# Rescheduling of the first RMS norm's sum of squares and reciprocal inside the opening projection loop

A Trainium2 kernel in Tile, reviewed for correctness before it was run.

## The reference

~~~python
import jax, jax.numpy as jnp
from jax import lax
import numpy as np
D_MODEL = 2048
BATCH = 1
SEQ = 512
DEPTH = 2
EXPAND = 2
D_INNER = EXPAND * D_MODEL
CONV_K = 4
EPS = 1e-6
LRU_WIDTH = D_INNER // 2
LRU_BLOCKS = 16
LRU_BLOCK = LRU_WIDTH // LRU_BLOCKS
LRU_C = 8.0
MLSTM_WIDTH = D_INNER - LRU_WIDTH
MLSTM_HEADS = 4
MLSTM_DV = MLSTM_WIDTH // MLSTM_HEADS
MLSTM_DQK = MLSTM_DV // 2
MLSTM_CHUNK = 64
MLSTM_GATE_IN = MLSTM_HEADS * (2 * MLSTM_DQK + MLSTM_DV)
EVEN_IN = LRU_WIDTH + MLSTM_WIDTH + D_INNER
SSD_HEADDIM = 64
SSD_HEADS = D_INNER // SSD_HEADDIM
SSD_GROUPS = 8
SSD_HPG = SSD_HEADS // SSD_GROUPS
SSD_STATE = 128
SSD_CHUNK = 128
SSD_CONV_DIM = D_INNER + 2 * SSD_GROUPS * SSD_STATE
SSD_IN = D_INNER + SSD_CONV_DIM + SSD_HEADS
N_EVEN = (DEPTH + 1) // 2
N_ODD = DEPTH // 2
kernel_name = "hybrid_rglru_mlstm_ssd_trunk"
def rmsnorm(x, w):
    xf = x.astype(jnp.float32)
    y = xf * lax.rsqrt(jnp.mean(xf * xf, axis=-1, keepdims=True) + EPS)
    return (y * w.astype(jnp.float32)).astype(x.dtype)
def causal_conv(x, w, b):
    s = x.shape[1]
    xp = jnp.pad(x, ((0, 0), (CONV_K - 1, 0), (0, 0)))
    y = b + w[0] * xp[:, 0:s]
    for tap in range(1, CONV_K):
        y = y + w[tap] * xp[:, tap:tap + s]
    return y
def rglru(x, w_a, b_a, w_x, b_x, lam):
    bn, s, _ = x.shape
    xb = x.reshape(bn, s, LRU_BLOCKS, LRU_BLOCK)
    r = jax.nn.sigmoid((jnp.einsum('bsni,nij->bsnj', xb, w_a).reshape(bn, s, LRU_WIDTH) + b_a).astype(jnp.float32))
    i = jax.nn.sigmoid((jnp.einsum('bsni,nij->bsnj', xb, w_x).reshape(bn, s, LRU_WIDTH) + b_x).astype(jnp.float32))
    log_a = -LRU_C * r * jax.nn.softplus(-lam.astype(jnp.float32))
    a = jnp.exp(log_a)
    u = jnp.sqrt(-jnp.expm1(2.0 * log_a)) * (i * x.astype(jnp.float32))
    def combine(left, right):
        a1, b1 = left
        a2, b2 = right
        return a1 * a2, a2 * b1 + b2
    _, h = lax.associative_scan(combine, (a, u), axis=1)
    return h
def mlstm_chunkwise(q, k, v, ig, lf):
    bn, nh, s, _ = q.shape
    nc = s // MLSTM_CHUNK
    def chunks(t):
        return jnp.moveaxis(t.reshape(bn, nh, nc, MLSTM_CHUNK, *t.shape[3:]), 2, 0)
    causal = jnp.tril(jnp.ones((MLSTM_CHUNK, MLSTM_CHUNK), dtype=bool))
    def step(carry, inp):
        c_mat, n_vec, m = carry
        qc, kc, vc, ic, fc = inp
        g = jnp.cumsum(fc, axis=-1)
        dmat = jnp.where(causal, g[..., :, None] - g[..., None, :] + ic[..., None, :], -jnp.inf)
        m_inter = g + m[..., None]
        m_j = jnp.maximum(m_inter, jnp.max(dmat, axis=-1))
        sc = jnp.einsum('bhld,bhsd->bhls', qc, kc) * jnp.exp(dmat - m_j[..., None])
        inter = jnp.exp(m_inter - m_j)
        num = jnp.einsum('bhls,bhsv->bhlv', sc, vc) + inter[..., None] * jnp.einsum('bhvd,bhld->bhlv', c_mat, qc)
        den = jnp.sum(sc, axis=-1) + inter * jnp.einsum('bhd,bhld->bhl', n_vec, qc)
        h = num / jnp.maximum(jnp.abs(den), jnp.exp(-m_j))[..., None]
        g_tot = g[..., -1]
        w = g_tot[..., None] - g + ic
        m_new = jnp.maximum(g_tot + m, jnp.max(w, axis=-1))
        decay = jnp.exp(g_tot + m - m_new)
        ws = jnp.exp(w - m_new[..., None])
        c_mat = decay[..., None, None] * c_mat + jnp.einsum('bhs,bhsv,bhsd->bhvd', ws, vc, kc)
        n_vec = decay[..., None] * n_vec + jnp.einsum('bhs,bhsd->bhd', ws, kc)
        return (c_mat, n_vec, m_new), h
    init = (jnp.zeros((bn, nh, MLSTM_DV, MLSTM_DQK), jnp.float32),
            jnp.zeros((bn, nh, MLSTM_DQK), jnp.float32),
            jnp.zeros((bn, nh), jnp.float32))
    _, hs = lax.scan(step, init, (chunks(q), chunks(k), chunks(v), chunks(ig), chunks(lf)))
    return jnp.moveaxis(hs, 0, 2).reshape(bn, nh, s, MLSTM_DV)
def lru_mlstm_layer(x, w_in, conv_l_w, conv_l_b, lru_wa, lru_ba, lru_wx, lru_bx, lru_lam,
                    conv_m_w, conv_m_b, w_q, w_k, w_v, w_o, w_if, b_if, m_norm, w_out):
    bn, s, _ = x.shape
    u = x @ w_in
    x_l, x_m, z = jnp.split(u, [LRU_WIDTH, LRU_WIDTH + MLSTM_WIDTH], axis=-1)
    y_l = rglru(causal_conv(x_l, conv_l_w, conv_l_b), lru_wa, lru_ba, lru_wx, lru_bx, lru_lam)
    x_mc = jax.nn.silu(causal_conv(x_m, conv_m_w, conv_m_b))
    xm_h = x_m.reshape(bn, s, MLSTM_HEADS, MLSTM_DV)
    xmc_h = x_mc.reshape(bn, s, MLSTM_HEADS, MLSTM_DV)
    q = jnp.einsum('bshi,hij->bshj', xmc_h, w_q)
    k = jnp.einsum('bshi,hij->bshj', xmc_h, w_k) * (MLSTM_DQK ** -0.5)
    v = jnp.einsum('bshi,hij->bshj', xm_h, w_v)
    o = jax.nn.sigmoid(jnp.einsum('bshi,hij->bshj', xm_h, w_o).astype(jnp.float32))
    gin = jnp.concatenate([q.reshape(bn, s, -1), k.reshape(bn, s, -1), v.reshape(bn, s, -1)], axis=-1)
    gates = (gin @ w_if + b_if).astype(jnp.float32)
    ig = jnp.transpose(gates[..., :MLSTM_HEADS], (0, 2, 1))
    lf = jnp.transpose(jax.nn.log_sigmoid(gates[..., MLSTM_HEADS:]), (0, 2, 1))
    to_bhs = lambda t: jnp.transpose(t, (0, 2, 1, 3)).astype(jnp.float32)
    h = mlstm_chunkwise(to_bhs(q), to_bhs(k), to_bhs(v), ig, lf)
    h = rmsnorm(jnp.transpose(h, (0, 2, 1, 3)), m_norm)
    y_m = (o * h).reshape(bn, s, MLSTM_WIDTH)
    y = jnp.concatenate([y_l, y_m], axis=-1).astype(x.dtype) * jax.nn.silu(z)
    return y @ w_out
def ssd_scan(xh, dt, a, bm, cm):
    bn, s = xh.shape[:2]
    nc = s // SSD_CHUNK
    ch = lambda t: t.reshape(bn, nc, SSD_CHUNK, *t.shape[2:])
    xdt = ch(xh * dt[..., None])
    da_cs = jnp.cumsum(ch(dt * a), axis=2)
    bm, cm = ch(bm), ch(cm)
    causal = jnp.tril(jnp.ones((SSD_CHUNK, SSD_CHUNK), dtype=bool))
    da_t = jnp.moveaxis(da_cs, 2, -1)
    decay = jnp.exp(jnp.where(causal, da_t[..., :, None] - da_t[..., None, :], -jnp.inf))
    cb = jnp.einsum('bclgn,bcsgn->bcgls', cm, bm)
    y_diag = jnp.einsum('bcgls,bcgels,bcsgep->bclgep', cb, decay, xdt)
    decay_states = jnp.exp(da_cs[:, :, -1:] - da_cs)
    states = jnp.einsum('bclgn,bclge,bclgep->bcgepn', bm, decay_states, xdt)
    chunk_decay = jnp.exp(da_cs[:, :, -1])
    def step(st, inp):
        new_st, dc = inp
        return dc[..., None, None] * st + new_st, st
    init = jnp.zeros((bn, SSD_GROUPS, SSD_HPG, SSD_HEADDIM, SSD_STATE), jnp.float32)
    _, s_in = lax.scan(step, init, (jnp.moveaxis(states, 1, 0), jnp.moveaxis(chunk_decay, 1, 0)))
    s_in = jnp.moveaxis(s_in, 0, 1)
    y_off = jnp.einsum('bclgn,bcgepn,bclge->bclgep', cm, s_in, jnp.exp(da_cs))
    return (y_diag + y_off).reshape(bn, s, SSD_GROUPS, SSD_HPG, SSD_HEADDIM)
def ssd_layer(x, w_in, conv_w, conv_b, dt_bias, a_log, d_skip, gnorm, w_out):
    bn, s, _ = x.shape
    u = x @ w_in
    z, xbc, dt = jnp.split(u, [D_INNER, D_INNER + SSD_CONV_DIM], axis=-1)
    xbc = jax.nn.silu(causal_conv(xbc, conv_w, conv_b))
    xs, bm, cm = jnp.split(xbc, [D_INNER, D_INNER + SSD_GROUPS * SSD_STATE], axis=-1)
    dt = jax.nn.softplus(dt.astype(jnp.float32) + dt_bias.astype(jnp.float32))
    a = -jnp.exp(a_log.astype(jnp.float32)).reshape(SSD_GROUPS, SSD_HPG)
    xh = xs.astype(jnp.float32).reshape(bn, s, SSD_GROUPS, SSD_HPG, SSD_HEADDIM)
    y = ssd_scan(xh, dt.reshape(bn, s, SSD_GROUPS, SSD_HPG), a,
                 bm.astype(jnp.float32).reshape(bn, s, SSD_GROUPS, SSD_STATE),
                 cm.astype(jnp.float32).reshape(bn, s, SSD_GROUPS, SSD_STATE))
    y = y + d_skip.astype(jnp.float32).reshape(SSD_GROUPS, SSD_HPG, 1) * xh
    y = y.reshape(bn, s, D_INNER).astype(x.dtype) * jax.nn.silu(z)
    y = rmsnorm(y.reshape(bn, s, SSD_GROUPS, D_INNER // SSD_GROUPS),
                gnorm.reshape(SSD_GROUPS, D_INNER // SSD_GROUPS)).reshape(bn, s, D_INNER)
    return y @ w_out
def setup_inputs(seed: int = 0) -> dict:
    key = jax.random.key(seed)
    ks = iter(jax.random.split(key, 40))
    nrm = lambda shape, scale: jax.random.normal(next(ks), shape, jnp.float32) * scale
    uni = lambda shape, lo, hi: jax.random.uniform(next(ks), shape, jnp.float32, lo, hi)
    ne, no, h = N_EVEN, N_ODD, MLSTM_HEADS
    x = jax.random.normal(next(ks), (BATCH, SEQ, D_MODEL), jnp.float32)
    a0 = uni((ne, LRU_WIDTH), 0.9, 0.999) ** (1.0 / LRU_C)
    dt0 = jnp.exp(uni((no, SSD_HEADS), float(np.log(1e-3)), float(np.log(1e-1))))
    return {
        "x": x,
        "e_norm": 1.0 + nrm((ne, D_MODEL), 0.05),
        "e_w_in": nrm((ne, D_MODEL, EVEN_IN), D_MODEL ** -0.5),
        "e_conv_l_w": nrm((ne, CONV_K, LRU_WIDTH), 0.5),
        "e_conv_l_b": nrm((ne, LRU_WIDTH), 0.02),
        "e_lru_wa": nrm((ne, LRU_BLOCKS, LRU_BLOCK, LRU_BLOCK), LRU_BLOCK ** -0.5),
        "e_lru_ba": nrm((ne, LRU_WIDTH), 0.02),
        "e_lru_wx": nrm((ne, LRU_BLOCKS, LRU_BLOCK, LRU_BLOCK), LRU_BLOCK ** -0.5),
        "e_lru_bx": nrm((ne, LRU_WIDTH), 0.02),
        "e_lru_lam": jnp.log(a0) - jnp.log1p(-a0),
        "e_conv_m_w": nrm((ne, CONV_K, MLSTM_WIDTH), 0.5),
        "e_conv_m_b": nrm((ne, MLSTM_WIDTH), 0.02),
        "e_w_q": nrm((ne, h, MLSTM_DV, MLSTM_DQK), MLSTM_DV ** -0.5),
        "e_w_k": nrm((ne, h, MLSTM_DV, MLSTM_DQK), MLSTM_DV ** -0.5),
        "e_w_v": nrm((ne, h, MLSTM_DV, MLSTM_DV), MLSTM_DV ** -0.5),
        "e_w_o": nrm((ne, h, MLSTM_DV, MLSTM_DV), MLSTM_DV ** -0.5),
        "e_w_if": nrm((ne, MLSTM_GATE_IN, 2 * h), MLSTM_GATE_IN ** -0.5),
        "e_b_if": jnp.concatenate([nrm((ne, h), 0.1), uni((ne, h), 3.0, 6.0)], axis=-1),
        "e_m_norm": 1.0 + nrm((ne, h, MLSTM_DV), 0.05),
        "e_w_out": nrm((ne, D_INNER, D_MODEL), D_INNER ** -0.5),
        "o_norm": 1.0 + nrm((no, D_MODEL), 0.05),
        "o_w_in": nrm((no, D_MODEL, SSD_IN), D_MODEL ** -0.5),
        "o_conv_w": nrm((no, CONV_K, SSD_CONV_DIM), 0.5),
        "o_conv_b": nrm((no, SSD_CONV_DIM), 0.02),
        "o_dt_bias": dt0 + jnp.log(-jnp.expm1(-dt0)),
        "o_a_log": jnp.log(uni((no, SSD_HEADS), 1.0, 16.0)),
        "o_d_skip": 1.0 + nrm((no, SSD_HEADS), 0.1),
        "o_gnorm": 1.0 + nrm((no, D_INNER), 0.05),
        "o_w_out": nrm((no, D_INNER, D_MODEL), D_INNER ** -0.5),
        "final_norm": 1.0 + nrm((D_MODEL,), 0.05),
    }
def reference(x, e_norm, e_w_in, e_conv_l_w, e_conv_l_b, e_lru_wa, e_lru_ba, e_lru_wx, e_lru_bx,
              e_lru_lam, e_conv_m_w, e_conv_m_b, e_w_q, e_w_k, e_w_v, e_w_o, e_w_if, e_b_if,
              e_m_norm, e_w_out, o_norm, o_w_in, o_conv_w, o_conv_b, o_dt_bias, o_a_log,
              o_d_skip, o_gnorm, o_w_out, final_norm):
    for layer in range(DEPTH):
        j = layer // 2
        if layer % 2 == 0:
            x = x + lru_mlstm_layer(
                rmsnorm(x, e_norm[j]), e_w_in[j], e_conv_l_w[j], e_conv_l_b[j], e_lru_wa[j],
                e_lru_ba[j], e_lru_wx[j], e_lru_bx[j], e_lru_lam[j], e_conv_m_w[j], e_conv_m_b[j],
                e_w_q[j], e_w_k[j], e_w_v[j], e_w_o[j], e_w_if[j], e_b_if[j], e_m_norm[j],
                e_w_out[j]).astype(x.dtype)
        else:
            x = x + ssd_layer(
                rmsnorm(x, o_norm[j]), o_w_in[j], o_conv_w[j], o_conv_b[j], o_dt_bias[j],
                o_a_log[j], o_d_skip[j], o_gnorm[j], o_w_out[j]).astype(x.dtype)
    return rmsnorm(x, final_norm)
_drawn_inputs = setup_inputs
def setup_inputs(seed=0):
    import zlib
    import numpy as np
    out = dict(_drawn_inputs(seed))
    spreads = {}
    factors = {'e_lru_ba': 61.584,
     'e_lru_bx': 35.969,
     'e_conv_m_b': 7.497,
     'e_m_norm': 4.146,
     'o_conv_b': 2.949}
    for name, (base, spread) in spreads.items():
        noise = np.random.default_rng([zlib.crc32(name.encode()), seed]).standard_normal(out[name].shape)
        drawn = base * np.exp(spread * noise) if base else spread * noise
        out[name] = __import__('jax').numpy.asarray(drawn.astype(out[name].dtype))
    for name, factor in factors.items():
        out[name] = (out[name] * factor).astype(out[name].dtype)
    return out
~~~

## The kernel before

This version passed the check below.

~~~python
from contextlib import ExitStack
import numpy as np
import concourse.bass as bass
import concourse.tile as tile
from concourse import mybir
from concourse._compat import with_exitstack
F32 = mybir.dt.float32
F32R = mybir.dt.float32r
AF = mybir.ActivationFunctionType
ALU = mybir.AluOpType
PSUM = bass.MemoryType.PSUM
DRAM = bass.MemoryType.DRAM
P = 128
S = 512
D = 2048
KD = D // P
EPS = 1e-6
NH = 4
NG = 8
_W = [
    ("e_norm", 16),
    ("ident", 128), ("mask", 128), ("o_norm", 16), ("f_norm", 16),
    ("cl_w", 64), ("cl_b", 16), ("ba", 16), ("bx", 16), ("lam", 16),
    ("cm_w", 64), ("cm_b", 16), ("m_norm", 16), ("b_i", 1), ("b_f", 1),
    ("oc_w", 192), ("oc_b", 48), ("dskip", 32), ("gnorm", 32),
    ("dt_b", 1), ("a_log", 1), ("gsel", 36),
]
OFF = {}
_o = 0
for _n, _c in _W:
    OFF[_n] = (_o, _c)
    _o += _c
NPAR = _o
NRES = OFF["gsel"][0]
LAG = dict(P=6, rs=2, late=3, dtr=15, CB=5, xtr=6, st=4, yo=1, att_rs=4, vtr=2, aitr=12, num=7, pr=2)
VB = (2, 2)
WARM = 7
QS = [(6, 10)] * (NG - 1) + [(4, 6)]
@with_exitstack
def trunk(ctx, tc, x_t, par, w_in0, w_qkvo, w_lru, w_if, w_out0, w_in1, w_out1, out):
    nc = tc.nc
    v, sc, gp, pe = nc.vector, nc.scalar, nc.gpsimd, nc.tensor
    MUL, ADD, SUB, MAX, MIN = ALU.mult, ALU.add, ALU.subtract, ALU.max, ALU.min
    cst = ctx.enter_context(tc.tile_pool(name="cst", bufs=1))
    pmm = ctx.enter_context(tc.tile_pool(name="pmm", bufs=3, space=PSUM))
    pax = ctx.enter_context(tc.tile_pool(name="pax", bufs=4, space=PSUM))
    pon = ctx.enter_context(tc.tile_pool(name="pon", bufs=1, space=PSUM))
    dr = ctx.enter_context(tc.tile_pool(name="dr", bufs=1, space=DRAM))
    def dma(o, i):
        return nc.sync.dma_start(o, i)
    prm = cst.tile([P, NRES], F32, name="prm")
    def pc(name, j=0, n=1):
        o = OFF[name][0] + j
        return prm[:, o:o + n]
    ident = pc("ident", 0, 128)
    mask = pc("mask", 0, 128)
    eps = cst.tile([P, 1], F32, name="eps")
    v.memset(eps, EPS)
    nlam = pc("e_norm", 0, 16)
    aiT = cst.tile([P, 16], F32, name="aiT")
    na = pc("a_log")[0:64]
    dc = pc("b_i", 0, 2)[0:64]
    wp = ctx.enter_context(tc.tile_pool(name="wp", bufs=1))
    cst3 = ctx.enter_context(tc.tile_pool(name="cst3", bufs=1))
    r_bc = cst3.tile([P, S], F32, name="r_bc")
    acc_t = cst3.tile([P, KD, S], F32, name="acc")
    acc = [acc_t[:, k] for k in range(KD)]
    xh = [cst3.tile([P, S], F32R, name=f"xh{k}") for k in range(KD)]
    xl = [cst3.tile([P, S], F32R, name=f"xl{k}") for k in range(KD)]
    xpairs = list(zip(xh, xl))
    cst2 = ctx.enter_context(tc.tile_pool(name="cst2", bufs=1))
    ones_r = cst2.tile([P, P], F32R, name="ones_r")
    ones = ones_r.bitcast(F32)
    raws = [cst2.tile([P, S + 32], F32, name=f"raw{i}")[:, :S + 3] for i in range(2)]
    for t in raws:
        v.memset(t[:, 0:3], 0.0)
    raw_i = [0]
    def next_raw():
        raw_i[0] += 1
        return raws[raw_i[0] % len(raws)]
    gens = []
    def spawn(g):
        gens.append([0, g])
        step(gens[-1])
    def step(e):
        try:
            e[0] = next(e[1])
        except StopIteration:
            gens.remove(e)
    def tick():
        for e in list(gens):
            e[0] -= 1
            if e[0] <= 0:
                step(e)
    def drain():
        while gens:
            tick()
    last_hi = []
    def load_w(src, dsts=(None, None), ahead=3000):
        out = []
        with tc.high_priority(offset=ahead):
            n = src.shape[-1]
            raw = wp.tile([P, 1024], F32, tag="wraw", name="wraw", bufs=2)
            dma(raw[:, :n], src)
            for i in range(0, n, 512):
                m = min(512, n - i)
                if dsts[i // 512] is None:
                    hi = wp.tile([P, 512], F32R, tag="whi", name="whi", bufs=4)
                    lo = wp.tile([P, 512], F32R, tag="wlo", name="wlo", bufs=4)
                else:
                    hi, lo = dsts[i // 512]
                split(hi[:, :m], lo[:, :m], raw[:, i:i + m])
                out.append((hi, lo))
        return out
    def mm3(ps, w, mov, first, last):
        (wh, wl), (mh, ml) = w, mov
        pe.matmul(ps, wh, mh, start=first, stop=False)
        pe.matmul(ps, wh, ml, start=False, stop=False)
        pe.matmul(ps, wl, mh, start=False, stop=last)
    def chunk(ps, w, mov, k, n):
        hi, lo = w
        for kk in range(4):
            ks = slice(kk * P, (kk + 1) * P)
            mm3(ps, (hi[:, ks], lo[:, ks]), mov[k + kk], k + kk == 0, k + kk == n - 1)
    def proj(ps, w, mov):
        for c in range(2):
            ws = load_w(w[c])
            for i in range(2):
                chunk(ps, ws[i], mov, 8 * c + 4 * i, KD)
                if (c, i) != (1, 1):
                    tick()
    def split(hi, lo, src):
        last_hi[:] = [sc.copy(hi, src)]
        return v.tensor_tensor(lo, src, hi.bitcast(F32), op=SUB)
    def mmt(name="mm"):
        return pmm.tile([P, S], F32, tag="mm", name=name)
    def axt(name="ax"):
        return pax.tile([P, S], F32, tag="ax", name=name)
    def recip(dst, src, w=S):
        for o in range(0, w, P):
            v.reciprocal(dst[:, o:o + P], src[:, o:o + P])
    def rstd(dst, ssq, n):
        hi, lo = st("rh", F32R), st("rl", F32R)
        split(hi, lo, ssq)
        yield LAG["rs"]
        ps = axt("rs")
        pe.matmul(ps, ones_r, hi, start=True, stop=False)
        pe.matmul(ps, ones_r, lo, start=False, stop=True)
        tmp = st("std")
        sc.activation(tmp, ps, AF.Sqrt, bias=eps, scale=1.0 / n)
        recip(dst, tmp)
    def log1p(dst, e, t1, t2):
        v.tensor_scalar(t1, e, 2.0, None, op0=ADD)
        v.reciprocal(t1, t1)
        v.tensor_tensor(t1, e, t1, op=MUL)
        v.tensor_tensor(t2, t1, t1, op=MUL)
        v.tensor_scalar(dst, t2, 1.0 / 15, 1.0 / 13, op0=MUL, op1=ADD)
        for c in (11, 9, 7, 5, 3, 1):
            v.tensor_tensor(dst, dst, t2, op=MUL)
            v.tensor_scalar(dst, dst, 1.0 / c, None, op0=ADD)
        v.scalar_tensor_tensor(dst, t1, 2.0, dst, op0=MUL, op1=MUL)
    def softplus(dst, x, s, t0, t1, t2):
        v.scalar_tensor_tensor(t0, x, -1.0, x, op0=MUL, op1=MAX)
        sc.activation(t0, t0, AF.Exp, scale=-1.0)
        log1p(dst, t0, t1, t2)
        v.tensor_scalar(t0, x, s, 0.0, op0=MUL, op1=MAX)
        v.tensor_tensor(dst, dst, t0, op=ADD)
    def evac(o, a, b, op):
        with tc.high_priority(offset=1000):
            v.tensor_tensor(o, a, b, op=op)
    def conv(dst, raw, w, b):
        sc.activation(dst, raw[:, 3:3 + S], AF.Identity, bias=b, scale=w[:, 3:4])
        for i in range(3):
            v.scalar_tensor_tensor(dst, raw[:, i:i + S], w[:, i:i + 1], dst, op0=MUL, op1=ADD)
    def prenorm(k, norm):
        last_hi[:] = [sc.mul(xh[k], acc[k], pc(norm, k))]
        v.scalar_tensor_tensor(xl[k], acc[k], pc(norm, k), xh[k].bitcast(F32), op0=MUL, op1=SUB)
    def sumsq(src, first, ssq, sq, eng=gp):
        if first:
            sc.activation(ssq, src, AF.Square)
        else:
            sc.activation(sq, src, AF.Square)
            eng.tensor_tensor(ssq, ssq, sq, op=ADD)
    def outproj(w_out, g, ys, js, done=None):
        for j in js:
            if j % 2 == 0:
                ws = load_w(w_out[j // 2, g])
            ps = mmt("po")
            chunk(ps, ws[j % 2], ys, 0, 4)
            evac(acc[j], acc[j], ps, ADD)
            if done is not None:
                done(j)
            tick()
    qd = [dr.tile([2, P, S], F32, name=f"qd{h}") for h in range(NH)]
    kd = [dr.tile([2, P, S], F32, name=f"kd{h}") for h in range(NH)]
    vd = [dr.tile([P, 4, S], F32, name=f"vd{h}") for h in range(NH)]
    od = [dr.tile([4, P, S], F32, name=f"od{h}") for h in range(NH)]
    md = dr.tile([2 * NH, S], F32, name="md")
    pL0 = tc.tile_pool(name="L0", bufs=1)
    L0 = pL0.__enter__()
    sp = [L0, 6]
    def st(name="s", dt=F32):
        return sp[0].tile([P, S], dt, tag="s", name=name, bufs=sp[1])
    zero = st("zero")[:, :P]
    gp.memset(zero, 0.0)
    warm = axt("warm")
    n0 = OFF["ident"][0]
    sc.dma_start(acc_t[:, 0:1], x_t[:, 0:1])
    dma(prm[:, :n0], par[:, :n0])
    raw0 = [wp.tile([P, 1024], F32, tag="wraw", name="wraw", bufs=2) for _ in range(2)]
    for a, b in ((0, 256), (256, 512)):
        dma(raw0[0][:, a:b], w_in0[16, 0, :, a:b])
    dma(acc_t[:, 1:2], x_t[:, 1:2])
    dma(raw0[0][:, 512:], w_in0[16, 0, :, 512:])
    dma(acc_t[:, 2:3], x_t[:, 2:3])
    dma(raw0[1], w_in0[16, 1])
    dma(acc_t[:, 3:4], x_t[:, 3:4])
    dma(acc_t[:, 4:6], x_t[:, 4:6])
    for _ in range(WARM):
        pe.matmul(warm[:, :P], zero, zero, start=True, stop=True)
    sc.activation(aiT[:, 0:1], eps, AF.Square)
    ssq0 = [st("ssq0"), st("ssq0b")]
    def sq_x(k):
        sumsq(acc[k], k < 2, ssq0[k % 2], None if k < 2 else st("sq"), gp if k % 2 else v)
    ps01 = [mmt("xm"), mmt("xm"), mmt("xm"), axt("xm")]
    queue, la, lv = [], None, None
    for k in range(KD):
        if k % 2 == 0:
            if k >= 4:
                raw = wp.tile([P, 1024], F32, tag="wraw", name="wraw", bufs=2)
                dma(raw, w_in0[16 + k // 4, k // 2 % 2])
                if k + 2 < KD:
                    dma(acc_t[:, k + 2:k + 4], x_t[:, k + 2:k + 4])
                if k == 8:
                    dma(prm[:, n0:], par[:, n0:NRES])
            else:
                raw = raw0[k // 2]
        hi = wp.tile([P, 512], F32R, tag="whi", name="whi", bufs=4)
        lo = wp.tile([P, 512], F32R, tag="wlo", name="wlo", bufs=4)
        o = 512 * (k % 2)
        with ExitStack() as q:
            if k:
                q.enter_context(tc.issue_after(la.ins))
                q.enter_context(tc.issue_after(lv.ins))
            prenorm(k, "e_norm")
            if k == 0:
                for i in (0, 256):
                    lv = split(hi[:, i:i + 256], lo[:, i:i + 256], raw[:, i:i + 256])
            else:
                lv = split(hi, lo, raw[:, o:o + 512])
            la = last_hi[0]
            if k >= 4:
                sq_x(k - 4)
        for w, m in ((hi, xh), (hi, xl), (lo, xh)):
            for t in range(4):
                pe.matmul(ps01[t], w[:, t * P:(t + 1) * P], m[k], start=(k == 0 and w is hi and m is xh),
                          stop=(k == KD - 1 and w is lo))
        if k == KD - 4:
            v.tensor_scalar(ones_r, mask, 0.0, 1.0, op0=MUL, op1=ADD)
    for k in range(KD - 4, KD):
        sq_x(k)
    v.tensor_tensor(ssq0[0], ssq0[0], ssq0[1], op=ADD)
    spawn(rstd(r_bc, ssq0[0], D))
    drain()
    def yslot(name):
        return (PB.tile([P, S], F32R, tag="yh", name=name + "h", bufs=6),
                PB.tile([P, S], F32R, tag="yl", name=name + "l", bufs=6))
    def xslot(name):
        return (PA.tile([P, S], F32R, tag="yh", name=name + "h", bufs=8),
                PA.tile([P, S], F32R, tag="yl", name=name + "l", bufs=8))
    pA = tc.tile_pool(name="A", bufs=1)
    PA = pA.__enter__()
    wif = PA.tile([P, 32, 8], F32, name="wif")
    dma(wif, w_if)
    ps_g = pon.tile([P, S], F32, tag="on", name="ps_g")
    v.memset(ps_g, 0.0)
    gcount = [0]
    def gate_mm(kt, rhs):
        for i in range(4):
            pe.matmul(ps_g[32 * i:32 * i + 8, :], wif[:, kt[i]], rhs[i],
                      start=(gcount[0] == 0), stop=(gcount[0] == 7), tile_position=(0, 32 * i))
        gcount[0] += 1
    for h in range(NH):
        xm, xc = [], []
        for t in range(4):
            j = 4 * h + t
            if j > 3:
                ps = axt("xm") if j == 4 else mmt("xm")
                proj(ps, w_in0[16 + j], xpairs)
            else:
                ps = ps01[j]
            raw = next_raw()
            evac(raw[:, 3:], ps, r_bc, MUL)
            m = xslot("xm")
            split(m[0], m[1], raw[:, 3:])
            xm.append(m)
            a = st("ca")
            conv(a, raw, pc("cm_w", 4 * j, 4), pc("cm_b", j))
            s = st("cs")
            sc.activation(s, a, AF.Sigmoid)
            v.tensor_tensor(a, a, s, op=MUL)
            c = xslot("xc")
            split(c[0], c[1], a)
            xc.append(c)
            tick()
            if j == 0:
                softplus(nlam, pc("lam", 0, 16), -1.0, *[st("ln")[:, :16] for _ in range(3)])
                v.tensor_scalar(nlam, nlam, -8.0, None, op0=MUL)
        zm = []
        for t in range(4):
            j = 4 * h + t
            ps = mmt("zm")
            proj(ps, w_in0[48 + j], xpairs)
            z = PA.tile([P, S], F32, tag="zm", name="zm", bufs=4)
            evac(z, ps, r_bc, MUL)
            s = st("zs")
            sc.activation(s, z, AF.Sigmoid)
            v.scalar_tensor_tensor(z, z, pc("m_norm", j), s, op0=MUL, op1=MUL)
            zm.append(z)
            tick()
        def vgen(vt, h, t):
            yield LAG["vtr"]
            pt = axt("vtr")
            for s in range(4):
                pe.transpose(pt[:, s * P:(s + 1) * P], vt[:, s * P:(s + 1) * P], ident)
            vn = PA.tile([P, 4, P], F32, tag="vn", name="vn", bufs=2)
            sc.copy(vn.rearrange("p a b -> p (a b)"), pt)
            dma(vd[h][:, :, t * P:(t + 1) * P], vn)
        def ggen(kt, rhs):
            yield 2
            gate_mm(kt, rhs)
        vts = []
        for t in range(4):
            if t % 2 == 0:
                ws = load_w(w_qkvo[h, 2 + t // 2])
            ps = mmt("v")
            chunk(ps, ws[t % 2], xm, 0, 4)
            vt = PA.tile([P, S], F32, tag="vt", name="vt", bufs=5)
            sc.copy(vt, ps)
            vts.append(vt)
            spawn(vgen(vt, h, t))
            tick()
        spawn(ggen([16 + 4 * h + t for t in range(4)], vts))
        for t in range(4):
            if t % 2 == 0:
                ws = load_w(w_qkvo[h, 4 + t // 2])
            ps = mmt("o")
            chunk(ps, ws[t % 2], xm, 0, 4)
            s = st("os")
            sc.activation(s, ps, AF.Sigmoid)
            v.tensor_tensor(zm[t], zm[t], s, op=MUL)
            dma(od[h][t], zm[t])
            tick()
        qk = []
        for t in range(4):
            if t % 2 == 0:
                ws = load_w(w_qkvo[h, 0 + t // 2])
            ps = mmt("qk")
            chunk(ps, ws[t % 2], xc, 0, 4)
            q = PA.tile([P, S], F32, tag="qk", name="qk", bufs=4)
            if t < 2:
                sc.copy(q, ps)
                dma(qd[h][t], q)
            else:
                sc.activation(q, ps, AF.Copy, scale=1.0 / 16)
                dma(kd[h][t - 2], q)
            qk.append(q)
            tick()
        spawn(ggen([2 * h, 2 * h + 1, 8 + 2 * h, 9 + 2 * h], qk))
    ready = []
    def gates():
        gsel = st("gsel")[:, :NPAR - NRES]
        dma(gsel, par[:, NRES:])
        g_s = st("gs")
        sc.copy(g_s, ps_g)
        yield 1
        pg = axt("pg")
        pe.matmul(pg[0:36], gsel, g_s, start=True, stop=True)
        g_i, g_f, g_t0, g_t1, g_t2 = [st(f"g{i}")[0:4] for i in range(5)]
        g_G = st("gG")[0:4]
        v.tensor_scalar(g_i, pg[0:4], pc("b_i")[0:4], None, op0=ADD)
        sc.copy(g_f, pg[32:36])
        v.tensor_scalar(g_f, g_f, pc("b_f")[0:4], None, op0=ADD)
        softplus(g_G, g_f, -1.0, g_t0, g_t1, g_t2)
        for c in range(4):
            cs = slice(c * P, (c + 1) * P)
            v.tensor_tensor_scan(g_t0[:, cs], ones[0:4], g_G[:, cs],
                                 0.0 if c == 0 else g_t0[:, c * P - 1:c * P], op0=MUL, op1=ADD)
        v.tensor_tensor(g_i, g_i, g_t0, op=ADD)
        v.tensor_tensor_scan(g_t1, g_i, g_i, 0.0, op0=MAX, op1=MAX)
        v.tensor_tensor(g_t2, g_t0, g_t1, op=SUB)
        sc.activation(g_t2, g_t2, AF.Exp)
        dma(md[0:NH], g_t1)
        dma(md[NH:2 * NH], g_t2)
        ready.append(True)
        yield LAG["aitr"]
        pt = axt("aitr")
        for s in range(4):
            pe.transpose(pt[:, 4 * s:4 * s + 4], g_i[:, s * P:(s + 1) * P], ident[0:4, 0:4])
        sc.copy(aiT, pt[:, 0:16])
        ready.append(True)
    def lru_tile(j, out_y):
        ps = mmt("xl")
        proj(ps, w_in0[j], xpairs)
        raw = next_raw()
        evac(raw[:, 3:], ps, r_bc, MUL)
        xc = PB.tile([P, S], F32, tag="xc", name="xc", bufs=1)
        conv(xc, raw, pc("cl_w", 4 * j, 4), pc("cl_b", j))
        ch = PB.tile([P, S], F32R, tag="ch", name="ch", bufs=1)
        cl = PB.tile([P, S], F32R, tag="cl", name="cl", bufs=1)
        split(ch, cl, xc)
        tick()
        psz = mmt("zl")
        proj(psz, w_in0[32 + j], xpairs)
        z = PB.tile([P, S], F32, tag="z", name="z", bufs=1)
        evac(z, psz, r_bc, MUL)
        spawn(lru_gates(j, xc, ch, cl, z, out_y))
        tick()
    def lru_gates(j, xc, ch, cl, z, out_y):
        yield LAG["pr"]
        (wh, wl), = load_w(w_lru[j])
        pr, pi = axt("pr"), axt("pi")
        for b, pg in ((0, pr), (1, pi)):
            ws = slice(b * P, (b + 1) * P)
            mm3(pg, (wh[:, ws], wl[:, ws]), (ch, cl), True, True)
        r = st("r")
        i = st("i")
        s = st("zs")
        sc.activation(r, pr, AF.Sigmoid, bias=pc("ba", j))
        sc.activation(i, pi, AF.Sigmoid, bias=pc("bx", j))
        sc.activation(s, z, AF.Sigmoid)
        v.tensor_tensor(z, z, s, op=MUL)
        v.tensor_tensor(i, i, xc, op=MUL)
        v.tensor_scalar(r, r, nlam[:, j:j + 1], None, op0=MUL)
        a = st("a")
        sc.activation(a, r, AF.Exp)
        sc.activation(r, r, AF.Tanh, scale=-1.0)
        a2 = st("a2")
        sc.activation(a2, a, AF.Square)
        v.scalar_tensor_tensor(r, a2, 1.0, r, op0=ADD, op1=MUL)
        sc.activation(r, r, AF.Sqrt)
        v.tensor_tensor(i, i, r, op=MUL)
        v.tensor_tensor_scan(r, a, i, 0.0, op0=MUL, op1=ADD)
        v.tensor_tensor(r, r, z, op=MUL)
        y = yslot("yl")
        split(y[0], y[1], r)
        out_y.append(y)
    def attention(h, yl, out_y):
        def at(name):
            return PB.tile([P, S], F32, tag="at", name=name, bufs=6)
        q = [at("q") for _ in range(2)]
        k = [at("k") for _ in range(2)]
        for t in range(2):
            dma(q[t], qd[h][t])
            dma(k[t], kd[h][t])
        while not ready:
            yield 1
        M, em = at("M"), at("em")
        dma(M, md[h].partition_broadcast(P))
        dma(em, md[NH + h].partition_broadcast(P))
        yield LAG["P"]
        while len(ready) < 2:
            yield 1
        pt = []
        for j in range(4):
            n = S - j * P
            if j < 3:
                p = st("Pt")[:, :n]
            else:
                p = PB.tile([P, n], F32, tag="P3", name="Pt", bufs=1)
            v.tensor_scalar(p, M[:, j * P:], aiT[:, 4 * j + h:4 * j + h + 1], 0.0, op0=SUB, op1=MAX)
            sc.activation(p, p, AF.Exp, scale=-1.0)
            gp.tensor_tensor(p[:, :P], p[:, :P], mask, op=MUL)
            ps = axt("S")
            for t in range(2):
                pe.matmul(ps[:, :n], k[t][:, j * P:(j + 1) * P], q[t][:, j * P:],
                          start=(t == 0), stop=(t == 1))
            v.tensor_tensor(p, p, ps[:, :n], op=MUL)
            if j < 3:
                ph = PB.tile([P, n], F32R, tag=f"Ph{j}", name="Ph", bufs=1)
                pl = PB.tile([P, n], F32R, tag=f"Pl{j}", name="Pl", bufs=1)
                split(ph, pl, p)
                p = (ph, pl)
            pt.append(p)
            if j == 1:
                yield 1
        hs = []
        def load_v(t):
            V = PB.tile([P, 4, P], F32, tag="V", name="V", bufs=VB[0])
            dma(V, vd[h][:, :, t * P:(t + 1) * P])
            vh = PB.tile([P, 3 * P], F32R, tag="vh", name="vh", bufs=VB[1])
            vl = PB.tile([P, 3 * P], F32R, tag="vl", name="vl", bufs=VB[1])
            split(vh, vl, V[:, 0:3].rearrange("p a b -> p (a b)"))
            return V, vh, vl
        vt = load_v(0)
        yield LAG["num"]
        for t in range(4):
            V, vh, vl = vt
            pn = axt("num")
            for j in range(3):
                js = slice(j * P, (j + 1) * P)
                mm3(pn[:, j * P:], (vh[:, js], vl[:, js]), pt[j], j == 0, False)
            pe.matmul(pn[:, 3 * P:], V[:, 3], pt[3], start=False, stop=True)
            if t == 0:
                pd = axt("den")
                for j in range(3):
                    pe.matmul(pd[:, j * P:], ones_r, pt[j][0], start=(j == 0), stop=False)
                    pe.matmul(pd[:, j * P:], ones_r, pt[j][1], start=False, stop=False)
                pe.matmul(pd[:, 3 * P:], ones, pt[3], start=False, stop=True)
                ad = st("ad")
                sc.activation(ad, pd, AF.Abs)
                v.tensor_tensor(em, em, ad, op=MAX)
                recip(em, em)
                ssq = st("ssq")
            if t < 3:
                vt = load_v(t + 1)
            hh = at("h")
            v.tensor_tensor(hh, pn, em, op=MUL)
            hs.append(hh)
            sumsq(hh, t == 0, ssq, None if t == 0 else st("sq"))
            yield 2
        yield LAG["att_rs"]
        yield from rstd(ssq, ssq, S)
        while len(yl) < 4:
            yield 1
        for t in range(4):
            og = PB.tile([P, S], F32, tag="og", name="og", bufs=1)
            dma(og, od[h][t])
            v.tensor_tensor(og, og, ssq, op=MUL)
            v.tensor_tensor(hs[t], hs[t], og, op=MUL)
            y = yslot("ym") if h < NH - 1 else xpairs[t]
            split(y[0], y[1], hs[t])
            out_y.append(y)
    drain()
    pA.__exit__(None, None, None)
    pB = tc.tile_pool(name="B", bufs=1)
    PB = pB.__enter__()
    spawn(gates())
    pend = None
    for g in range(4):
        yl, ym = [], []
        spawn(attention(g, yl, ym))
        for t in range(4):
            lru_tile(4 * g + t, yl)
            if t < 2 and pend is not None:
                assert len(pend[t]) == 4
                outproj(w_out0, 4 * t + g - 1, pend[t], range(KD if t == 0 or g < 3 else 8))
        pend = (yl, ym)
        if g == 2:
            ym2 = ym
    outproj(w_out0, 6, ym2, range(8, KD))
    while len(ym) < 4:
        tick()
    outproj(w_out0, 7, ym, range(KD))
    assert len(yl) == 4
    ssq1 = st("ssq1")
    def last(j):
        prenorm(j, "o_norm")
        sumsq(acc[j], j == 0, ssq1, None if j == 0 else st("sq"))
    outproj(w_out0, 3, yl, range(KD), done=last)
    dad = dr.tile([64, S], F32, name="dad")
    ed = dr.tile([64, S], F32, name="ed")
    dcd = dr.tile([64, 2], F32, name="dcd")
    ps = mmt("dt")
    proj(ps, w_in1[80], xpairs)
    spawn(rstd(r_bc, ssq1, D))
    drain()
    pB.__exit__(None, None, None)
    pL0.__exit__(None, None, None)
    L1 = ctx.enter_context(tc.tile_pool(name="L1", bufs=1))
    sp[0], sp[1] = L1, 5
    def lt(tag, bufs=1, shape=(P, S), dt=F32):
        return L1.tile(list(shape), dt, tag=tag, name=tag, bufs=bufs)
    dasT, dtT, dwT = [lt(n, shape=(P, 4, 64)) for n in ("dasT", "dtT", "dwT")]
    dcb = lt("dcb", shape=(P, 64, 2))
    def dtgen():
        d0, dt, t0, t1, t2 = [lt("xs", 5)[0:64] for _ in range(5)]
        v.tensor_tensor(d0, ps[0:64], r_bc[0:64], op=MUL)
        v.tensor_scalar(d0, d0, pc("dt_b")[0:64], None, op0=ADD)
        softplus(dt, d0, 1.0, t0, t1, t2)
        sc.activation(na, pc("a_log")[0:64], AF.Exp)
        v.tensor_scalar(na, na, -1.0, None, op0=MUL)
        v.tensor_scalar(t0, dt, na, None, op0=MUL)
        for c in range(4):
            cs = slice(c * P, (c + 1) * P)
            v.tensor_tensor_scan(d0[:, cs], ones[0:64], t0[:, cs], 0.0, op0=MUL, op1=ADD)
            sc.activation(t1[:, cs], d0[:, cs], AF.Exp, scale=-1.0, bias=d0[:, (c + 1) * P - 1:(c + 1) * P])
        dma(dad, d0)
        sc.activation(t2, d0, AF.Exp)
        dma(ed, t2)
        v.tensor_copy(dc, t2.rearrange("p (c l) -> p c l", l=P)[:, 1:3, P - 1])
        dma(dcd, dc)
        dma(dcb.rearrange("p a b -> p (a b)"), dcd.rearrange("a b -> (a b)").partition_broadcast(P))
        v.tensor_tensor(t1, t1, dt, op=MUL)
        yield LAG["dtr"]
        for src, dst in ((d0, dasT), (dt, dtT), (t1, dwT)):
            pt = axt("dtr")
            for c in range(4):
                pe.transpose(pt[:, c * 64:(c + 1) * 64], src[:, c * P:(c + 1) * P], ident[0:64, 0:64])
            sc.copy(dst.rearrange("p a b -> p (a b)"), pt[:, 0:256])
        ready.append(True)
    def yslot1(name):
        return lt("yh", 6, dt=F32R), lt("yl", 6, dt=F32R)
    def xbc(j, dst):
        ps = mmt("xbc")
        proj(ps, w_in1[32 + j], xpairs)
        raw = next_raw()
        evac(raw[:, 3:], ps, r_bc, MUL)
        conv(dst, raw, pc("oc_w", 4 * j, 4), pc("oc_b", j))
        s = st("xs")
        sc.activation(s, dst, AF.Sigmoid)
        v.tensor_tensor(dst, dst, s, op=MUL)
    def bcgen(G):
        Bt, Ct = G["Bt"], G["Ct"]
        CB, Bn = lt("CB", shape=(P, 4, P)), lt("Bn", shape=(P, 3 * P))
        G["CB"], G["Bn"] = CB, Bn
        yield LAG["CB"]
        ps = axt("CB")
        for c in range(4):
            cs = slice(c * P, (c + 1) * P)
            pe.matmul(ps[:, cs], Bt[:, cs], Ct[:, cs], start=True, stop=True)
        v.tensor_tensor(CB, ps.rearrange("p (c l) -> p c l", l=P),
                        mask.unsqueeze(1).to_broadcast([P, 4, P]), op=MUL)
        ps = axt("Btr")
        for c in range(3):
            cs = slice(c * P, (c + 1) * P)
            pe.transpose(ps[:, cs], Bt[:, cs], ident)
        sc.copy(Bn, ps[:, :3 * P])
        G["bc"] = True
    def pair(G, t, xs):
        Ct, CB, Bn = G["Ct"], G["CB"], G["Bn"]
        j = 4 * G["g"] + t
        h0 = 2 * j
        pts = []
        dabs = []
        for e in range(2):
            dab = lt("dab", 2)
            dma(dab, dad[h0 + e].partition_broadcast(P))
            dabs.append(dab)
        E = lt("E", 1)
        dma(E[0:64], ed[h0].partition_broadcast(64))
        dma(E[64:128], ed[h0 + 1].partition_broadcast(64))
        yield LAG["xtr"]
        assert G["bc"] and len(ready) == 3
        ps = axt("xtr")
        for c in range(4):
            cs = slice(c * P, (c + 1) * P)
            pe.transpose(ps[:, cs], xs[:, cs], ident)
        p4 = ps.rearrange("p (c h d) -> p c h d", h=2, d=64)
        xdt = lt("xdt", 2, (P, 4, P))
        xw = lt("xw", 2, (P, 3, P))
        v.tensor_tensor(xw.rearrange("p c (h d) -> p c h d", d=64), p4[:, 0:3],
                        dwT[:, 0:3, h0:h0 + 2].unsqueeze(3).to_broadcast([P, 3, 2, 64]), op=MUL)
        v.tensor_tensor(xdt.rearrange("p c (h d) -> p c h d", d=64), p4,
                        dtT[:, :, h0:h0 + 2].unsqueeze(3).to_broadcast([P, 4, 2, 64]), op=MUL)
        for e in range(2):
            pt = lt("Pt", 2, (P, 4, P))
            for c in range(4):
                v.tensor_scalar(pt[:, c], dabs[e][:, c * P:(c + 1) * P], dasT[:, c, h0 + e:h0 + e + 1], 0.0,
                                op0=SUB, op1=MIN)
            sc.activation(pt, pt, AF.Exp)
            v.tensor_tensor(pt, pt, CB, op=MUL)
            pts.append(pt)
        yield LAG["st"]
        pst = axt("st")
        for c in range(3):
            cs = slice(c * P, (c + 1) * P)
            pe.matmul(pst[:, cs], Bn[:, cs], xw[:, c], start=True, stop=True)
        Sx = lt("Sx", 1, (P, 3, P))
        sc.copy(Sx[:, 0], pst[:, 0:P])
        for c in (1, 2):
            v.tensor_tensor(Sx[:, c].rearrange("p (h d) -> p h d", d=64),
                            Sx[:, c - 1].rearrange("p (h d) -> p h d", d=64),
                            dcb[:, h0:h0 + 2, c - 1].unsqueeze(2).to_broadcast([P, 2, 64]), op=MUL)
            v.tensor_tensor(Sx[:, c], Sx[:, c], pst[:, c * P:(c + 1) * P], op=ADD)
        pd = axt("yd")
        for c in range(4):
            for e in range(2):
                pe.matmul(pd[e * 64:(e + 1) * 64, c * P:(c + 1) * P], xdt[:, c, e * 64:(e + 1) * 64],
                          pts[e][:, c], start=True, stop=True)
        v.scalar_tensor_tensor(xs, xs, pc("dskip", j), pd, op0=MUL, op1=ADD)
        yield LAG["yo"]
        po = axt("yo")
        for c in range(1, 4):
            cs = slice(c * P, (c + 1) * P)
            pe.matmul(po[:, cs], Sx[:, c - 1], Ct[:, cs], start=True, stop=True)
        v.tensor_tensor(E[:, P:], E[:, P:], po[:, P:], op=MUL)
        v.tensor_tensor(xs[:, P:], xs[:, P:], E[:, P:], op=ADD)
        G["y"][t] = xs
    def ztile(G, t):
        j = 4 * G["g"] + t
        ps = mmt("z")
        proj(ps, w_in1[j], xpairs)
        z = lt("z", 1)
        evac(z, ps, r_bc, MUL)
        s = st("zs")
        sc.activation(s, z, AF.Sigmoid)
        v.tensor_tensor(z, z, s, op=MUL)
        def fin():
            while G["y"][t] is None:
                yield 1
            y = G["y"][t]
            v.tensor_tensor(y, y, z, op=MUL)
            if t == 0:
                G["ssq"] = lt("ssq")
            sumsq(y, t == 0, G["ssq"], None if t == 0 else st("sq"))
            G["n"] += 1
        spawn(fin())
    def late(G):
        while G["n"] < 4:
            yield 1
        yield LAG["late"] if G["g"] < NG - 1 else 1
        ssq = G["ssq"]
        yield from rstd(ssq, ssq, S)
        for t in range(4):
            y = G["y"][t]
            v.scalar_tensor_tensor(y, y, pc("gnorm", 4 * G["g"] + t), ssq, op0=MUL, op1=MUL)
            if G["g"] == NG - 1 and t >= 2:
                p = xpairs[KD - 4 + t]
            else:
                p = yslot1("y")
            split(p[0], p[1], y)
            G["out"].append(p)
    spawn(dtgen())
    prev = None
    for g in range(NG):
        G = dict(g=g, bc=False, y=[None] * 4, n=0, out=[])
        G["Bt"], G["Ct"] = lt("Bt"), lt("Ct")
        xbc(32 + g, G["Bt"])
        tick()
        xbc(40 + g, G["Ct"])
        spawn(bcgen(G))
        tick()
        def q(lo, hi):
            if prev is not None and hi > lo:
                assert len(prev["out"]) == 4
                outproj(w_out1, prev["g"], prev["out"], range(lo, hi))
        for t in range(4):
            xs = lt("xs", 5)
            xbc(4 * g + t, xs)
            spawn(pair(G, t, xs))
            tick()
            if t == 1:
                q(0, QS[g][0])
        for t in range(4):
            ztile(G, t)
            tick()
            if t == 1:
                q(*QS[g])
        spawn(late(G))
        q(QS[g][1], KD)
        prev = G
    drain()
    wl = []
    for j in range(0, KD, 2):
        wl += load_w(w_out1[j // 2, NG - 1], (xpairs[j], xpairs[j + 1]) if j < KD - 2 else (None, None))
    H = S // 2
    for hf in range(2):
        hs = slice(hf * H, (hf + 1) * H)
        ssq = st("ssq2")[:, :H]
        for j in range(KD):
            pst = mmt("po")
            for kk in range(4):
                ks = slice(kk * P, (kk + 1) * P)
                y = prev["out"][kk]
                mm3(pst[:, :H], (wl[j][0][:, ks], wl[j][1][:, ks]), (y[0][:, hs], y[1][:, hs]), kk == 0, kk == 3)
            a = acc[j][:, hs]
            evac(a, a, pst[:, :H], ADD)
            if j < KD - 1:
                sumsq(a, j == 0, ssq, None if j == 0 else st("sq")[:, :H])
            else:
                sq = st("sq")[:, :H]
                sc.activation(sq, a, AF.Square)
            sc.mul(a, a, pc("f_norm", j))
        r = r_bc[:, hs]
        ps = axt("rs")
        pe.matmul(ps[:, :H], ones, ssq, start=True, stop=False)
        pe.matmul(ps[:, :H], ones, sq, start=False, stop=True)
        std = st("std")[:, :H]
        sc.activation(std, ps[:, :H], AF.Sqrt, bias=eps, scale=1.0 / D)
        recip(r, std, H)
        done = 0
        for j in range(KD):
            a = acc[j][:, hs]
            (gp if j in (1, 4, 7, 10, 13) else v).tensor_tensor(a, a, r, op=MUL)
            if j in (3, 7, 11, 13, 15):
                dma(out[hf, :, done:j + 1], acc_t[:, done:j + 1, hs])
                done = j + 1
def _cm(vec):
    return np.ascontiguousarray(vec.reshape(-1, P).T)
def _wpack(w):
    k, n = w.shape
    return np.ascontiguousarray(
        w.reshape(k // 1024, 8, P, n // P, P).transpose(3, 0, 2, 1, 4)).reshape(n // P, k // 1024, P, 1024)
def _wpair(w):
    k, n = w.shape
    return np.ascontiguousarray(
        w.reshape(k // 512, 4, P, n // 256, 2, P).transpose(3, 0, 2, 4, 1, 5)).reshape(n // 256, k // 512, P, 1024)
def _kfirst(w):
    q = w[16:20].reshape(4, 2, P, 4, 2, P).transpose(1, 3, 2, 4, 0, 5)
    w[16:20] = q.reshape(4, 2, P, 1024)
    return w
def _taps(w):
    t, c = w.shape
    return np.ascontiguousarray(w.reshape(t, c // P, P).transpose(2, 1, 0)).reshape(P, -1)
def _col(vec, at=0):
    o = np.zeros((P, 1), np.float32)
    o[at:at + vec.shape[0], 0] = vec
    return o
def _pack(i):
    i = {k: np.asarray(a) for k, a in i.items()}
    gsel = np.zeros((P, 36), np.float32)
    for b in range(4):
        for c in range(2 * NH):
            gsel[32 * b + c, c if c < NH else 32 + c - NH] = 1.0
    par = {
        "ident": np.eye(P, dtype=np.float32),
        "mask": np.triu(np.ones((P, P), np.float32)),
        "gsel": gsel,
        "e_norm": _cm(i["e_norm"][0]), "o_norm": _cm(i["o_norm"][0]), "f_norm": _cm(i["final_norm"]),
        "cl_w": _taps(i["e_conv_l_w"][0]), "cl_b": _cm(i["e_conv_l_b"][0]),
        "ba": _cm(i["e_lru_ba"][0]), "bx": _cm(i["e_lru_bx"][0]), "lam": _cm(i["e_lru_lam"][0]),
        "cm_w": _taps(i["e_conv_m_w"][0]), "cm_b": _cm(i["e_conv_m_b"][0]),
        "m_norm": _cm(i["e_m_norm"][0].reshape(-1)),
        "b_i": _col(i["e_b_if"][0, :NH]), "b_f": _col(i["e_b_if"][0, NH:]),
        "oc_w": _taps(i["o_conv_w"][0]), "oc_b": _cm(i["o_conv_b"][0]),
        "dskip": _cm(np.repeat(i["o_d_skip"][0], 64)), "gnorm": _cm(i["o_gnorm"][0]),
        "dt_b": _col(i["o_dt_bias"][0]), "a_log": _col(i["o_a_log"][0]),
    }
    par = np.concatenate([par[n] for n, _ in _W], axis=1)
    w_if = i["e_w_if"][0].reshape(32, P, 2 * NH).transpose(1, 0, 2)
    qkvo = np.stack([
        np.concatenate([_wpair(i[n][0, h])[:, 0] for n in ("e_w_q", "e_w_k", "e_w_v", "e_w_o")])
        for h in range(NH)])
    w1 = i["o_w_in"][0]
    w1 = np.concatenate([w1, np.zeros((D, 64), np.float32)], axis=1)
    return {
        "x_t": np.ascontiguousarray(i["x"][0].T.reshape(KD, P, S).transpose(1, 0, 2)),
        "par": np.ascontiguousarray(par),
        "w_in0": _kfirst(_wpack(i["e_w_in"][0])),
        "w_qkvo": np.ascontiguousarray(qkvo),
        "w_lru": np.concatenate([i["e_lru_wa"][0], i["e_lru_wx"][0]], axis=2),
        "w_if": np.ascontiguousarray(w_if),
        "w_out0": _wpair(i["e_w_out"][0]),
        "w_in1": _wpack(w1),
        "w_out1": _wpair(i["o_w_out"][0]),
    }
def kernel(**inputs):
    import concourse.bacc as bacc
    from concourse.bass_utils import run_bass_kernel_spmd
    packed = _pack(inputs)
    nc = bacc.Bacc("TRN2", target_bir_lowering=False, num_devices=1)
    arrays, args = {}, []
    for name, a in packed.items():
        arrays[f"in_{name}_dram"] = a
        args.append(nc.dram_tensor(f"in_{name}_dram", a.shape, F32, kind="ExternalInput").ap())
    args.append(nc.dram_tensor("out_0_dram", (2, P, KD, S // 2), F32, kind="ExternalOutput").ap())
    with tile.TileContext(nc) as tc:
        trunk(tc, *args)
    r = run_bass_kernel_spmd(nc, [arrays], core_ids=[0])
    o = r.results[0]["out_0_dram"]
    return np.ascontiguousarray(o.transpose(0, 3, 2, 1)).reshape(1, S, D)
~~~

## The change

The opening loop streams `x_t` and the first four mLSTM weight tiles while accumulating four projections k-first, and it also gathers the squares of x for the first RMS norm. The change processes two squares per trip from k = 4 on instead of one. The sum is then complete by k = 12, and the ones-matmul, square root and reciprocal for `r_bc` run under the last four trips' matmuls. The tail after the loop disappears, so the first evacuations find `r_bc` ready.

~~~diff
--- before.py
+++ after.py
@@ -222,9 +222,9 @@
     ssq0 = [st("ssq0"), st("ssq0b")]
     def sq_x(k):
         sumsq(acc[k], k < 2, ssq0[k % 2], None if k < 2 else st("sq"), gp if k % 2 else v)
     ps01 = [mmt("xm"), mmt("xm"), mmt("xm"), axt("xm")]
-    queue, la, lv = [], None, None
+    la = lv = None
     for k in range(KD):
         if k % 2 == 0:
             if k >= 4:
                 raw = wp.tile([P, 1024], F32, tag="wraw", name="wraw", bufs=2)
@@ -248,21 +248,20 @@
                     lv = split(hi[:, i:i + 256], lo[:, i:i + 256], raw[:, i:i + 256])
             else:
                 lv = split(hi, lo, raw[:, o:o + 512])
             la = last_hi[0]
-            if k >= 4:
-                sq_x(k - 4)
+            if 4 <= k < 12:
+                sq_x(2 * k - 8)
+                sq_x(2 * k - 7)
         for w, m in ((hi, xh), (hi, xl), (lo, xh)):
             for t in range(4):
                 pe.matmul(ps01[t], w[:, t * P:(t + 1) * P], m[k], start=(k == 0 and w is hi and m is xh),
                           stop=(k == KD - 1 and w is lo))
-        if k == KD - 4:
+        if k == 12:
             v.tensor_scalar(ones_r, mask, 0.0, 1.0, op0=MUL, op1=ADD)
-    for k in range(KD - 4, KD):
-        sq_x(k)
-    v.tensor_tensor(ssq0[0], ssq0[0], ssq0[1], op=ADD)
-    spawn(rstd(r_bc, ssq0[0], D))
-    drain()
+            v.tensor_tensor(ssq0[0], ssq0[0], ssq0[1], op=ADD)
+            spawn(rstd(r_bc, ssq0[0], D))
+            drain()
     def yslot(name):
         return (PB.tile([P, S], F32R, tag="yh", name=name + "h", bufs=6),
                 PB.tile([P, S], F32R, tag="yl", name=name + "l", bufs=6))
     def xslot(name):
~~~

## The check

The check is the build for the chip, then a run in the instruction-level simulator with its race detector on. The run must end, and the outputs must be finite and agree with the reference within bounds. The ways it can end:

A. it passes
B. a data race: two accesses to the same memory (SBUF, PSUM or DRAM) that nothing orders, a PSUM bank conflict among them
C. a semaphore race: a wait that different increments can meet, or an increment or clear that is not ordered with a wait and can change what the wait sees
D. deadlock or hang: instructions wait on each other for ever, whether the build finds the cycle, the simulator stops, or the run times out
E. NaN or inf turns up in an output or on the way
F. wrong values: finite, but they differ from the reference by more than the check allows
G. a read of memory that was never written or still holds another tile's data, or an access out of bounds
H. the build refuses the kernel: no space, an operand or instruction that the hardware rules do not allow, or a check of the builder such as low-precision accumulation
I. the chip stops the program with an error

## The review, before the run

**Who writes `acc` and who reads it.** This is the riskiest point, because the squares were brought forward while the loads stayed where they were. Before the loop, DMAs fill `acc_t` columns 0, 1, 2, 3 and `4:6`. Inside the loop, on even k ≥ 4, `dma(acc_t[:, k + 2:k + 4], x_t[:, k + 2:k + 4])` loads two more columns. The reads are now `sq_x(2 * k - 8)` and `sq_x(2 * k - 7)`. Trip by trip:

- k=4 reads 0,1, k=5 reads 2,3 and k=6 reads 4,5. All were loaded before the loop.
- k=7 reads 6,7, loaded at k=4.
- k=8 reads 8,9, loaded at k=6.
- k=9 reads 10,11, loaded at k=8.
- k=10 reads 12,13, loaded at the top of k=10 itself.
- k=11 reads 14,15. Their load is `acc_t[:, 14:16]`, issued at k=12.

The reader advances two columns per trip and the loader two columns per two trips. The reader overtakes the loader on its last trip.

Tile derives dependencies from the order in which the code issues instructions. At k=11 no write of columns 14 and 15 exists, so the Square gets no wait for one. The k=12 DMA instead gets a write-after-read dependency on the Square. The wrong order is therefore enforced, which makes this neither a race nor a deadlock.

The earlier code read `k - 4`, so columns 14 and 15 were squared only after the loop.

**What those bytes hold.** `acc_t` is one `bufs=1` tile in `cst3`, and the pools opened before it are still open. No earlier tile owned its bytes, and no other line writes columns 14 and 15 before k=12. The simulator has NaN there. `sc.activation(sq, src, AF.Square)` reads it, and the NaN goes to `ssq0[0]` and `ssq0[1]`, through the ones matmul to `r_bc`, and into every evacuation that multiplies by `r_bc`. The tile itself was already written in other columns, so slot allocation gives no objection.

**`xh`, `xl` and the projections.** `prenorm(k)` reads `acc[k]`. Columns 14 and 15 are used at k=14 and 15, after the k=12 load. Safe.

**`ones_r`.** It is written at k == 12, the same trip as before, from `mask`, which is loaded at k=8. The `rstd` matmuls come later in program order. Safe.

**Two-way sum.** Even columns go to `ssq0[0]` on Vector and odd ones to `ssq0[1]` on GpSimd. The initialising squares (k < 2) both occur at trip 4. The combining add at k=12 follows all sixteen. Counts are right.

**PSUM.** `rstd` takes an `axt` bank while `ps01` is still accumulating. `ps01` holds three `pmm` banks and one of four `pax` banks, and `warm` held another. A free bank remains, so `start=True` on `rs` cannot clear the written bits of an open projection group.

**Slots of tag "s".** There are six: `zero` (dead after the warm-up), `ssq0`, `ssq0b`, and rotating `sq`, `rh`, `rl`, `std`. Each short-lived tile has a reader already issued. No cycle is visible.

**`issue_after`.** The extra squares take edges to the previous trip's `la` and `lv`, which never wait on them. Safe.

**Generators.** Only `rstd` is in `gens` at k=12, and `drain()` finishes it there. The removed `queue` has no remaining user in the function.

**Place of least trust:** `sq_x(2 * k - 8)` / `sq_x(2 * k - 7)` at k=11, against the load at k=12. The remaining doubt is whether the simulator reports an unwritten read or the NaN that it yields. The root fault is the unwritten read.

A 2%, B 2%, C 1%, D 2%, E 32%, F 2%, G 57%, H 1%, I 1%.

Forecast: G

## The result

The version read memory that it had not written, or went out of bounds.

~~~text
RuntimeError: Attempt to read data for sbuf tensor acc_80 (id: 10) accessed memory that's uninitialized
~~~

## The repair

A later version passed the same check. Against the failing version:

~~~diff
--- before.py
+++ after.py
@@ -229,8 +229,8 @@
             if k >= 4:
                 raw = wp.tile([P, 1024], F32, tag="wraw", name="wraw", bufs=2)
                 dma(raw, w_in0[16 + k // 4, k // 2 % 2])
-                if k + 2 < KD:
-                    dma(acc_t[:, k + 2:k + 4], x_t[:, k + 2:k + 4])
+                for i in {4: (6,), 6: (8, 10), 8: (12,), 10: (14,)}.get(k, ()):
+                    dma(acc_t[:, i:i + 2], x_t[:, i:i + 2])
                 if k == 8:
                     dma(prm[:, n0:], par[:, n0:NRES])
             else:
~~~

## Why

**The fault.** The change doubled the rate at which the opening loop reads `acc` for the squares and left the loads at their old rate. The new lines are `sq_x(2 * k - 8)` and `sq_x(2 * k - 7)` under `if 4 <= k < 12:`. The loads stayed at `dma(acc_t[:, k + 2:k + 4], x_t[:, k + 2:k + 4])`, once on each even trip from k = 4 while `k + 2 < KD`, with `KD` = 16.

The DMAs before the loop fill columns 0 to 5. Counted out from there:

| Columns | Loaded at | Squared at |
|---|---|---|
| 6, 7 | k = 4 | k = 7 |
| 8, 9 | k = 6 | k = 8 |
| 10, 11 | k = 8 | k = 9 |
| 12, 13 | top of k = 10 | k = 10 |
| 14, 15 | k = 12 | k = 11 |

The lead shrinks until the reader passes the loader on the last pair. At k = 11 the code issues `sc.activation(sq, src, AF.Square)` on `acc[14]` and `acc[15]`. No earlier line has written those columns.

Tile derives waits from the order in which the code issues accesses. The Square therefore has no load to wait for, and the load at k = 12 is a later write to bytes already read. That gives a write-after-read order, the wrong way round but firm, so the failure is not a race.

`acc_t` is one tile named `acc`, matching `acc_80` in the tool's message. It has a slot because other columns were written, so nothing objects at build time. The simulator stops at the read itself: "accessed memory that's uninitialized".

The version before squared column `k - 4` in trip k and left columns 12 to 15 for after the loop. All loads had been issued by then, and it passed.

**The repair.** The table `{4: (6,), 6: (8, 10), 8: (12,), 10: (14,)}` replaces the fixed pair per even trip. Columns 14 and 15 are now loaded at k = 10, one trip before their squares. The Square then has an earlier write to depend on and reads real x. The sums are unchanged in form, so this cures the fault and does not merely silence the check. The version passed.

The entry `10: (14,)` is the one that removes the fault. Moving columns 10, 11 from k = 8 to k = 6, and columns 12, 13 from k = 10 to k = 8, is not needed for correctness: their loads already preceded their squares in code order. With the table, the even trips k = 4, 8 and 10 load one pair each and k = 6 loads two, and the two moved pairs get more lead. Leaving the other loads in place and adding columns 14, 15 at k = 10 should also suffice (not run).

The move of `rstd` and `drain()` to k = 12, the combining add and the removal of `queue` have nothing to do with the failure. All of them stand in the version that passed.

**Not settled.** The message names the tensor, not the column or the instruction. Columns 14 and 15 follow from the count above. Which of the two columns was read first is not shown. How far the timing improved is not shown either.

## On a chip

The code says it would do harm: the Squares of columns 14 and 15 would take in whatever SBUF held there, and those columns are 256 of the 2048 channels in the mean behind `r_bc`, which scales every `w_in0` projection of the first layer. The likely outcome is silently wrong or non-finite output. No skill page or run shown says what those bytes hold on a chip, or that a chip would object.

## The review in hindsight

The review named the fault and the letter. The deciding step was the table of trips, ending in "k=11 reads 14,15. Their load is `acc_t[:, 14:16]`, issued at k=12." It then reasoned that no write existed when the Square was issued, which separated an unwritten read from a race or a deadlock.

One step was loose. It followed NaN from the Square "through the ones matmul to `r_bc`, and into every evacuation", as if the run would go on, and so left 32% on E. The run stopped at the first read of those bytes, before any NaN could travel. The review did say that the root fault was the unwritten read and chose G on that ground. Its checks of slots, banks, `ones_r` and the two-way sum are consistent with the repaired version, which keeps all of those lines and passes.

## What to carry to other kernels

When a change speeds up or moves forward a consumer inside a loop, write out for every trip which index it reads and which trip loads that index, through to the last pair. A loader and a reader with different strides can agree for most of the loop and cross only at its end. Automatic dependency tracking orders accesses as the code issues them, so a read placed before its load gets no wait on that load: it reads unwritten memory, or older data where the bytes were written before, and need not show up as a race.
